# A change to a kernel

A Trainium2 kernel in Tile. Each change is traced through the code before it is run; then its result is given, and at the end why.

## The inputs

From the reference program:

~~~python
D_MODEL = 1024
BATCH = 1
SEQ = 2048
DEPTH = 2
DEC_BATCH = 8
DEC_SEQ = 4
PAST_LEN = 2048
PAGE_SIZE = 128
D_MIX = D_MODEL
HEAD_DIM = 64
ATT_WIDTH = D_MIX // 2
ATT_HEADS = ATT_WIDTH // HEAD_DIM
ATT_KV_HEADS = ATT_HEADS // 4
GROUP = ATT_HEADS // ATT_KV_HEADS
KV_WIDTH = ATT_KV_HEADS * HEAD_DIM
WINDOW = 128
ROPE_DIM = HEAD_DIM // 4
ROPE_THETA = 500000.0
DN_DK = 128
DN_DV = 128
DN_WIDTH = D_MIX - ATT_WIDTH
DN_HEADS = DN_WIDTH // DN_DV
DN_CONV_CH = DN_HEADS * (2 * DN_DK + DN_DV)
CONV_W = 4
CHUNK = 64
N_IN = 2 * ATT_WIDTH + 2 * KV_WIDTH + DN_CONV_CH + DN_WIDTH + 2 * DN_HEADS
EPS = 1e-6
kernel_name = 'hybrid_swa_sink_gated_delta_step'
F32 = jnp.float32
_drawn_inputs = setup_inputs
def setup_inputs(seed: int = 0) -> dict:
    key = jax.random.key(seed)
    ks = jax.random.split(key, 20)
    wb = min(WINDOW, PAST_LEN)
    nrm = jax.random.normal
    x_prompt = nrm(ks[0], (BATCH, SEQ, D_MODEL), F32)
    x_sample = nrm(ks[1], (DEC_BATCH, DEC_SEQ, D_MODEL), F32)
    cache_win_k = nrm(ks[2], (DEPTH, DEC_BATCH, wb, ATT_KV_HEADS, HEAD_DIM), F32)
    cache_win_v = nrm(ks[3], (DEPTH, DEC_BATCH, wb, ATT_KV_HEADS, HEAD_DIM), F32)
    state_conv = nrm(ks[4], (DEPTH, DEC_BATCH, CONV_W - 1, DN_CONV_CH), F32)
    state_delta = 0.1 * nrm(ks[5], (DEPTH, DEC_BATCH, DN_HEADS, DN_DK, DN_DV), F32)
    norm_g = 1.0 + 0.02 * nrm(ks[6], (DEPTH, D_MODEL), F32)
    w_in = nrm(ks[7], (DEPTH, D_MODEL, N_IN), F32) * (D_MODEL ** -0.5)
    q_norm_g = 1.0 + 0.02 * nrm(ks[8], (DEPTH, HEAD_DIM), F32)
    k_norm_g = 1.0 + 0.02 * nrm(ks[9], (DEPTH, HEAD_DIM), F32)
    sinks = 0.5 * nrm(ks[10], (DEPTH, ATT_HEADS), F32)
    conv_w = nrm(ks[11], (DEPTH, CONV_W, DN_CONV_CH), F32) * (CONV_W ** -0.5)
    a_log = jnp.log(jax.random.uniform(ks[12], (DEPTH, DN_HEADS), F32, 1.0, 16.0))
    dt = jnp.exp(jax.random.uniform(ks[13], (DEPTH, DN_HEADS), F32, math.log(1e-3), math.log(1e-1)))
    dt_bias = dt + jnp.log(-jnp.expm1(-dt))
    dn_norm_g = 1.0 + 0.02 * nrm(ks[14], (DEPTH, DN_DV), F32)
    w_out = nrm(ks[15], (DEPTH, D_MIX, D_MODEL), F32) * (D_MIX ** -0.5)
    return {'x_prompt': x_prompt, 'x_sample': x_sample, 'cache_win_k': cache_win_k,
            'cache_win_v': cache_win_v, 'state_conv': state_conv, 'state_delta': state_delta,
            'norm_g': norm_g, 'w_in': w_in, 'q_norm_g': q_norm_g, 'k_norm_g': k_norm_g,
            'sinks': sinks, 'conv_w': conv_w, 'a_log': a_log, 'dt_bias': dt_bias,
            'dn_norm_g': dn_norm_g, 'w_out': w_out}
def setup_inputs(seed=0):
    import zlib
    import numpy as np
    out = dict(_drawn_inputs(seed))
    spreads = {}
    factors = {'q_norm_g': 32.147, 'sinks': 200.0, 'dn_norm_g': 5.034}
    for name, (base, spread) in spreads.items():
        noise = np.random.default_rng([zlib.crc32(name.encode()), seed]).standard_normal(out[name].shape)
        drawn = base * np.exp(spread * noise) if base else spread * noise
        out[name] = __import__('jax').numpy.asarray(drawn.astype(out[name].dtype))
    for name, factor in factors.items():
        out[name] = (out[name] * factor).astype(out[name].dtype)
    return out
~~~

## The kernel

This version passes the check below. Parts that the changes do not touch are left out, as marked.

~~~python
from contextlib import ExitStack, nullcontext
from types import SimpleNamespace
import numpy as np
import concourse.bass as bass
import concourse.tile as tile
from concourse import mybir
from concourse._compat import with_exitstack
F32 = mybir.dt.float32
F32R = mybir.dt.float32r
BF16 = mybir.dt.bfloat16
I32 = mybir.dt.int32
AF = mybir.ActivationFunctionType
ALU = mybir.AluOpType
AX = mybir.AxisListType
P = 128
D = 1024
SEQ = 2048
DEPTH = 2
NB_S = 8
LS = 4
TS = NB_S * LS
PAST = 2048
HD = 64
WIN = 128
DC = 1536
EPS = 1e-6
T = 512
NG = SEQ // T
NT = T // P
W0C = 264
NEG = -1.0e30
LOG1P_C = [1.0 / (2 * n + 1) for n in range(8)]
BLOCKS = [(True, 0), (True, 1), (False, 0), (True, 2), (True, 3), (True, 4), (True, 5), (False, 1), (True, 6), (True, 7)]
Z_KQV = (W0C, W0C + 1024, W0C + 1536)
Z_AQ, Z_DG, Z_AG = W0C + 512, W0C + 2048, W0C + 2560
C_ID, C_U, C_SU, C_SL = 0, 128, 256, 384
C_END = 512
W = dict(k1=4, pre0=13, pre1=19, q0=17, q1=31, inv0=20, inv1=41, invv=-3, att0=23, att1=46, qk0=36, qk1=38, sc0=44, sc1=52, sa0=-4, sa1=17, sp0=7, sp1=26, sh0=60, shd=8, shl=10, wla=4, wraw=3, xn0=2, xn1=8, sla=3, md0=53, md1=55, ma0=45)
R3 = 3 * TS
S_COS, S_SIN, S_U, S_B, S_TRI, S_STR, S_BM = 0, 16, 32, 128, 224, 256, 288
S_END = 296
def _constants():
    i = np.arange(P)
    c = np.zeros((P, C_END), np.float32)
    c[:, C_ID:C_ID + P] = np.eye(P, dtype=np.float32)
    c[:, C_U:C_U + P] = i[:, None] <= i[None, :]
    c[:, C_SU:C_SU + P] = i[None, :] > i[:, None]
    c[:, C_SL:C_SL + P] = i[None, :] < i[:, None]
    tri = np.where(i[:, None] <= i[None, :], 0.0, NEG)
    half = 8
    inv = np.power(np.float32(500000.0), -np.arange(half, dtype=np.float32) / np.float32(half)).astype(np.float32)
    def tables(pos):
        ang = pos.astype(np.float32)[:, None] * inv[None, :]
        co, si = np.cos(ang), np.sin(ang)
        return np.concatenate([co, co], 1), np.concatenate([-si, si], 1)
    rot = np.zeros((NG, P, 2, NT, 16), np.float32)
    for b in range(SEQ // P):
        co, si = tables(b * P + i)
        rot[b // NT, :, 0, b % NT], rot[b // NT, :, 1, b % NT] = co, si
    s = np.zeros((R3, S_END), np.float32)
    t = np.arange(TS)
    co, si = tables(PAST + t % LS)
    same = (t[:, None] // LS) == (t[None, :] // LS)
    for i in range(3):
        r = slice(i * TS, (i + 1) * TS)
        s[r, S_COS:S_COS + 16] = co
        s[r, S_SIN:S_SIN + 16] = si
        for j in range(3):
            s[r, S_U + j * TS:S_U + (j + 1) * TS] = same & (t[:, None] <= t[None, :])
            s[r, S_B + j * TS:S_B + (j + 1) * TS] = same
        s[r, S_TRI:S_TRI + TS] = np.where(same & (t[:, None] <= t[None, :]), 0.0, NEG)
        s[r, S_STR:S_STR + TS] = same & (t[:, None] < t[None, :])
        s[r, S_BM:S_BM + NB_S] = (t[:, None] // LS) == np.arange(NB_S)[None, :]
    row = np.arange(P)
    b4, l = row // 32, row % 4
    m = np.full((P, 2, 160), NEG, np.float32)
    for b2 in range(2):
        m[:, b2, :WIN] = np.where(np.arange(WIN)[None, :] > l[:, None], 0.0, NEG)
        ok = ((b2 * 4 + b4)[:, None] == (t // LS)[None, :]) & ((t % LS)[None, :] <= l[:, None])
        m[:, b2, WIN:] = np.where(ok, 0.0, NEG)
# ... lines 81 to 87 left out
def run(gen):
    while True:
        try:
            next(gen)
        except StopIteration as e:
            return e.value
class Tasks:
    def __init__(self):
        self.t = []
        self.at = 0
    def add(self, gen, n, s, e):
        self.t.append([gen, n, s, e, 0])
    def step(self):
        self.at += 1
        for x in self.t:
            gen, n, s, e, done = x
            if self.at > s:
                want = n if self.at >= e else n * (self.at - s) // (e - s)
                while x[4] < want:
                    next(gen, None)
# ... lines 108 to 113 left out
def hybrid_kernel(ctx, tc, a):
    nc = tc.nc
    V, A, G, PE = nc.vector, nc.scalar, nc.gpsimd, nc.tensor
    def pool(name, bufs=1, space=None):
        kw = {} if space is None else {"space": space}
        return ctx.enter_context(tc.tile_pool(name=name, bufs=bufs, **kw))
    cp = pool("cp")
# ... lines 121 to 131 left out
    def f4(shape, dt=F32, name="f4"):
        return f4p.tile(shape, dt, tag="f4", name=name, bufs=5)
    def f2(shape, dt=F32, name="f2"):
        return f2p.tile(shape, dt, tag="f2", name=name, bufs=9)
    def g8(shape, name):
        return gp.tile(shape, F32, tag="g8", name=name, bufs=3)
    def mmt(shape):
        return ps_mm.tile(shape, F32, tag="mm", name="mm")
    def xt_(shape):
        return ps_x.tile(shape, F32, tag="x", name="px")
    def smt(shape, nm, bufs=2):
        return sm.tile(shape, F32, tag=nm, name=nm, bufs=bufs)
    dma = nc.sync.dma_start
    cst = cp.tile([P, C_END], F32, name="cst")
# ... lines 146 to 148 left out
    ones = cp.tile([P, P], F32, name="ones")
    identb = cp.tile([P, P], BF16, name="identb")
    tsb = cp.tile([P, P + 16], BF16, name="tsb")
    trib, selb = tsb[:, 0:P], tsb[:, P:]
    cs_s = cp.tile([R3, S_END], F32, name="cs_s")
    junk = cp.tile([P, P], BF16, name="junk")
    negc = cp.tile([P, 1], F32, name="negc")
    def rsqrt(out, x):
        n, m = x.shape
        t = sm.tile([P, 16], F32, tag="rs_t", name="rs_t", bufs=2)[:n, :m]
        V.tensor_scalar(t.bitcast(I32), x.bitcast(I32), 1, None, op0=ALU.logical_shift_right)
        V.tensor_scalar(out.bitcast(I32), t.bitcast(I32), -1, 0x5F3759DF, op0=ALU.mult, op1=ALU.add)
        for _ in range(3):
            V.scalar_tensor_tensor(t, out, -0.5, x, op0=ALU.mult, op1=ALU.mult)
            V.tensor_mul(t, t, out)
            V.scalar_tensor_tensor(out, t, 1.5, out, op0=ALU.add, op1=ALU.mult)
    def silu2(out, z, n, m):
        th = f2([P, m], name="th")
        A.activation(th[:n], z, AF.Tanh, scale=0.5)
        V.scalar_tensor_tensor(out, th[:n], 1.0, z, op0=ALU.add, op1=ALU.mult)
    kT = gp.tile([P, 4, (NT + 1) * P], F32R, tag="kT", name="kT", bufs=1)
    y1 = dr.tile([NG, 8, P, T], F32, name="y1")
    ys1 = dr.tile([TS, D], F32, name="ys1")
    def pieces_of(l):
        for k in range(8):
            yield a["w0"][l, :, k:k + 1, :], False
        for feat, b in BLOCKS:
            if feat:
                for i in range(4):
                    yield a["wf"][l, b, :, 2 * i:2 * i + 2, :], False
            else:
                for k in range(8):
                    yield a["wt"][l, b, :, k:k + 1, :], False
# ... lines 182 to 184 left out
    def pieces():
        for l in range(DEPTH):
            stash = []
            for gi in range(NG):
                for n, (src, out) in enumerate(pieces_of(l)):
                    if gi == 0:
                        kk, m = src.shape[1:]
                        stash.append(dr.tile([P, 2, kk, m], F32, name=f"hl{l}_{n}"))
                    yield src, stash[n], gi == 0, gi == 0 or (gi == 2 and out)
    wsrc = pieces()
    wready = []
    def fetch(first=False):
        while len(wready) < W["wla"]:
# ... lines 198 to 201 left out
            with nullcontext() if first else tc.high_priority():
                raw = None
                if whole:
                    raw = wp.tile([P, kk, m], F32, tag="raw", name="raw", bufs=W["wraw"])
                    dma(raw, src)
                hl = wp.tile([P, 2, kk, m], F32R, tag="hl", name="hl", bufs=W["wla"] + 1)
                if split:
                    A.copy(hl[:, 0], raw)
                    G.tensor_sub(hl[:, 1], raw, hl[:, 0].bitcast(F32))
                else:
                    dma(hl.bitcast(F32), half)
            wready.append([hl[:, 0], hl[:, 1], raw, False, (half, hl.bitcast(F32)) if split else None])
    def getw():
        fetch()
        w = wready.pop(0)
        if w[4]:
            dma(*w[4])
        return w
    PASSES = ((0, 0), (0, 1), (1, 0))
    tk = Tasks()
    def layer(l):
        L = SimpleNamespace(l=l)
        def lt(shape, nm, src=None):
            t = lp.tile(shape, F32, tag=nm, name=nm, bufs=1)
            if src is not None:
                dma(t, src)
            return t
        L.x_in, L.xs_in = (a["x_prompt"], a["x_sample"]) if l == 0 else (y1, ys1)
        L.y_out, L.ys_out = (y1, ys1) if l == 0 else (a["y_prompt"], a["y_sample"])
        L.g8 = smt([P, 8], "g8")
        dma(L.g8, a["norm_g"][l])
# ... lines 233 to 246 left out
        V.tensor_scalar(L.dngh, dng, 0.5, None, op0=ALU.mult)
        L.halo = lt([P, 12, 3], "halo")
        V.memset(L.halo, 0.0)
        L.S = gp.tile([P, 4, P], F32, tag="S", name="S", bufs=2)
        V.memset(L.S, 0.0)
        L.vt = None
        L.zs = dr.tile([TS, 3336], F32, name=f"zs{l}")
        L.xxs = dr.tile([NB_S, 7, DC], F32, name=f"xxs{l}")
        dma(L.xxs[:, 0:3, :], a["state_conv"][l])
        yield
    def x_norm(L, gi, out, first=False):
        xs = []
        for i in range(4):
            x = f4([P, 2, T], name="x")
            dma(x, L.x_in[gi, 2 * i:2 * i + 2].rearrange("k p t -> p k t"))
            xs += [x[:, 0], x[:, 1]]
        yield
        for k in range(8):
            sq = f2([P, T], name="xsq")
            A.activation(sq, xs[k], AF.Square)
            if k == 0:
                acc = sq
            else:
                V.tensor_add(acc, acc, sq)
            if k % 2:
# ... lines 272 to 279 left out
        R = xt_([P, T])
        for tt in range(NT):
            PE.matmul(R[:, tt * P:(tt + 1) * P], rs[:, tt:tt + 1].to_broadcast([P, P]), ident, start=True, stop=True)
        if not first:
            pr, R = R, f2([P, T], name="R")
            A.copy(R, pr)
        out += [xs, R]
        yield
    def x_scale(L, kh, x, out):
        xT = tp_.tile([P, 2, 4, T], F32R, tag="T", name="xT", bufs=2)
        out.append(xT)
        xs, R = x
        for i in range(4):
            k = 4 * kh + i
            V.scalar_tensor_tensor(xs[k], xs[k], L.g8[:, k:k + 1], R, op0=ALU.mult, op1=ALU.mult)
            A.copy(xT[:, 0, i], xs[k])
            V.tensor_sub(xT[:, 1, i], xs[k], xT[:, 0, i].bitcast(F32))
            yield
    def sx_stage(L, out):
        xst = f4([TS, D], name="xst")
        dma(xst, L.xs_in)
        yield
        ss, rs = smt([TS, 1], "sxss"), smt([TS, 1], "sxrs")
        A.activation(f2([TS, D], BF16, name="xsq"), xst, AF.Square, accum_out=ss)
# ... lines 304 to 306 left out
        V.tensor_scalar(xst, xst, rs, None, op0=ALU.mult)
        yield
        sT = wk.tile([P, 8, TS], F32, tag="sT", name="sxT", bufs=1)
        pt = xt_([P, 8, TS])
        for k in range(8):
            PE.transpose(pt[:, k, :], xst[:, k * P:(k + 1) * P], ident[:TS, :TS])
        V.tensor_mul(sT, pt, L.g8.unsqueeze(2).to_broadcast([P, 8, TS]))
        out.append(sT)
        yield
    def head_norm_rope(x, n, gain, cos, sin):
        _, aa, bb, _ = x.shape
        m = aa * bb
        xf = x.rearrange("p a b d -> p (a b) d")
        sq = f4([P, m, HD], name="sq")
        A.activation(sq[:n], xf, AF.Square)
        ss = smt([P, 16], "qss")
# ... lines 323 to 325 left out
        rsqrt(r[:n, :m], ss[:n, :m])
        V.tensor_mul(xf, xf, r[:n, :m].unsqueeze(2).to_broadcast([n, m, HD]))
        if gain is not None:
            V.tensor_mul(xf, xf, gain[:n].unsqueeze(1).to_broadcast([n, m, HD]))
        tt = f2([P, 2, 16, 16], name="rope")
        t1, t2 = (tt[:n, i, :m].rearrange("p (a b) d -> p a b d", a=aa) for i in range(2))
        V.tensor_mul(t1, x[:, :, :, 0:16], cos.unsqueeze(2).to_broadcast([n, aa, bb, 16]))
        V.tensor_mul(t2[:, :, :, 0:8], x[:, :, :, 8:16], sin[:, :, 0:8].unsqueeze(2).to_broadcast([n, aa, bb, 8]))
        V.tensor_mul(t2[:, :, :, 8:16], x[:, :, :, 0:8], sin[:, :, 8:16].unsqueeze(2).to_broadcast([n, aa, bb, 8]))
        V.tensor_add(x[:, :, :, 0:16], t1, t2)
    def gates(L, ba, n, c):
# ... lines 337 to 339 left out
        x = smt([P, c, 4], "sx")
        V.tensor_add(x[:n], ba[:n, :, 4:8], L.dtb[:n].unsqueeze(1).to_broadcast([n, c, 4]))
        u = smt([P, c, 4], "su")
        V.scalar_tensor_tensor(u[:n], x[:n], -1.0, x[:n], op0=ALU.mult, op1=ALU.max)
# ... lines 344 to 361 left out
    def delta_out(po, rq, rq2, gate, on, n):
        m = po.shape[1]
        so = smt([P, 4], "so")[:n, :m]
        for h in range(m):
            A.activation(junk[:n], po[:n, h], AF.Square, accum_out=so[:, h:h + 1])
        V.tensor_mul(so, so, rq2)
        V.tensor_scalar(so, so, EPS, None, op0=ALU.add)
        ro = smt([P, 4], "ro")[:n, :m]
        rsqrt(ro, so)
        V.tensor_mul(ro, ro, rq)
        for h in range(m):
            V.scalar_tensor_tensor(on[:n, h], po[:n, h], ro[:, h:h + 1], gate[:n, h], op0=ALU.mult, op1=ALU.mult)
    def qscale(ss, n, m):
        rq = smt([P, 16], "rq")[:n, :m]
        rsqrt(rq, ss)
        V.tensor_scalar(rq, rq, P ** -0.5, None, op0=ALU.mult)
        rq2 = smt([P, 16], "rq2")[:n, :m]
        V.scalar_tensor_tensor(rq2, rq, 1.0 / P, rq, op0=ALU.mult, op1=ALU.mult)
        return rq, rq2
    def kscale(ss, b2, n, m):
        cc = smt([P, 16], "cc")[:n, :m]
        V.reciprocal(cc, ss)
        V.scalar_tensor_tensor(cc, cc, 0.5, b2, op0=ALU.mult, op1=ALU.mult)
        sqv = smt([P, 16], "sqv")[:n, :m]
        rsqrt(sqv, ss)
        V.scalar_tensor_tensor(sqv, sqv, 0.5, ss, op0=ALU.mult, op1=ALU.mult)
        return cc, sqv
    def block(X, n, kpp, feat, consume, sg=None, every=1):
        na = n // P if feat else NT
        pss = [mmt([P, T] if feat else [P, n]) for _ in range(na)]
        for i in range(8 // kpp):
            w = getw()
# ... lines 394 to 396 left out
            for u in range(na):
                us = slice(u * P, (u + 1) * P)
                for kk in range(kpp):
                    k = kpp * i + kk
                    for q, (xh, wh) in enumerate(PASSES):
                        xx, ww = X(k)[:, xh], w[wh][:, kk]
                        lhs, rhs = (ww[:, us], xx) if feat else (xx[:, us], ww)
                        PE.matmul(pss[u], lhs, rhs, start=(k == 0 and q == 0), stop=(k == 7 and q == 2))
                if i == 8 // kpp - 1:
                    consume(u, pss[u])
            if sg is not None:
                for x in wready[:W["sla"]]:
                    sg.step(x)
            if i % every == every - 1:
                tk.step()
    class SampleProducts:
        def __init__(self, sT, blocks):
            self.gen = self.run(sT, blocks)
            next(self.gen)
        def step(self, piece):
            if not piece[3] and piece[2] is not None:
                piece[3] = True
                try:
                    self.gen.send(piece[2])
                except StopIteration:
                    pass
        def run(self, sT, blocks):
            raw = yield
            for n, kpp, consume in blocks:
# ... lines 426 to 428 left out
                for i in range(8 // kpp):
# ... lines 430 to 434 left out
                    if i == 8 // kpp - 1:
                        zt = f2([TS, n], name="zt")
                        for p in range(parts):
                            zp = zt[:, p * m:(p + 1) * m]
                            A.copy(zp, pz[TS * p:TS * p + TS])
                            if kpp == 2:
                                V.tensor_add(zp, zp, pz[TS * (2 + p):TS * (3 + p)])
                        consume(zt)
                    raw = yield
    def sample_projections(L, sT):
        zcol = [0]
        def zstore(zt):
            n = zt.shape[1]
            dma(L.zs[:, zcol[0]:zcol[0] + n], zt)
            zcol[0] += n
        return SampleProducts(sT, [(W0C, 1, zstore)] + [(256, 2, zstore) if feat else (512, 1, zstore) for feat, _ in BLOCKS])
    def group(L, gi, xT, sg):
        l, halo, convw = L.l, L.halo, L.convw
        t0, at0 = gi * T, tk.at
        g = {}
        def add(gen, n, s, e):
            tk.add(gen, n, at0 + s, at0 + e)
        def proj(n, kpp, feat, consume, every=1):
            block(lambda k: xT[k // 4][:, :, k % 4], n, kpp, feat, consume, sg, every)
        g["ba"] = smt([P, NT, 8], "ba")
        if gi > 0:
            V.tensor_copy(kT[:, :, 0:P], kT[:, :, NT * P:].bitcast(F32))
        vts = [L.vt]
        kall = f2([P, NT, 2, HD], name="kall")
        rot = smt([P, 2, NT, 16], "rot")
        dma(rot, a["const_r"][gi])
        cos, sin = rot[:, 0], rot[:, 1]
        NC = NT * 4
        cosq, sinq = smt([P, NT, 16], "cosq", 1), smt([P, NT, 16], "sinq", 1)
        def gain(s, n):
            return L.qkg[:, 1, s:s + n].unsqueeze(1).to_broadcast([P, NT, n])
        V.tensor_mul(cosq, cos, gain(0, 16))
        V.tensor_mul(sinq[:, :, 0:8], sin[:, :, 0:8], gain(8, 8))
        V.tensor_mul(sinq[:, :, 8:16], sin[:, :, 8:16], gain(0, 8))
        def kv_consume(tt, ps):
            A.copy(kall[:, tt], ps[:, 0:128])
            vt = wk.tile([P, P], F32, tag="vt", name="vt", bufs=6)
            V.tensor_copy(vt, ps[:, 128:256])
            V.tensor_copy(g["ba"][:, tt, :], ps[:, 256:264])
            vts.append(vt)
        def k_task():
            head_norm_rope(kall, P, L.qkg[:, 0], cos, sin)
            if gi == NG - 1:
                dma(a["p_win_k"][l, 0], kall[:, NT - 1])
                dma(a["p_win_v"][l, 0].rearrange("t k d -> t (k d)"), vts[NT])
# ... lines 485 to 495 left out
        def gate_task():
# ... lines 497 to 501 left out
            for i in (0, 2, 3):
                V.tensor_copy(gx[:, i, 0:NC], gf)
            pt = xt_([P, P])
            PE.matmul(pt, gx.rearrange("p a b -> p (a b)"), umat, start=True, stop=True)
            G3 = g["G3"] = sm.tile([P, P], BF16, tag="G3", name="G3", bufs=2)
# ... lines 507 to 512 left out
            yield
            pg = xt_([P, 2, NC])
            PE.matmul(pg[:, 0], umat, gf, start=True, stop=True)
            PE.matmul(pg[:, 1], ones, gf, start=True, stop=True)
            GG = smt([P, 2, NC], "GG")
            V.tensor_copy(GG, pg)
            nG = g["nG"] = smt([P, NC], "nG")
            V.tensor_scalar(nG, GG[:, 0], -1.0, None, op0=ALU.mult)
            eG = g["eG"] = smt([P, NC], "eG")
            A.activation(eG, GG[:, 0], AF.Exp)
            neG = g["neG"] = smt([P, NC], "neG")
            V.tensor_scalar(neG, eG, -1.0, None, op0=ALU.mult)
            ekd = g["ekd"] = smt([P, NC], "ekd")
            V.tensor_sub(ekd, GG[:, 1], GG[:, 0])
            A.activation(ekd, ekd, AF.Exp)
            gl = g["gl"] = smt([P, NC], "gl")
            A.activation(gl, GG[:, 1], AF.Exp)
            yield
        def q_task(qhs):
            for hb in range(2):
                head_norm_rope(qhs[hb], P, None, cosq, sinq)
                yield
            g["q"] = []
            for tt in range(NT):
                q = gp.tile([P, 4, 2, P], F32R, tag="q", name="q", bufs=5)
                pt = xt_([P, 4, P])
                for j in range(4):
                    PE.transpose(pt[:, j], qhs[j // 2][:, tt, 2 * (j % 2):2 * (j % 2) + 2, :].rearrange("p a d -> p (a d)"),
                                 ident)
                for kv in range(2):
                    r, o = (slice(HD * s, HD * s + HD) for s in (kv, 1 - kv))
                    A.copy(q[r, :, kv], pt[r])
                    V.tensor_sub(q[o, :, kv], pt[r], q[r, :, kv].bitcast(F32))
                g["q"].append(q)
                yield
        def att_task():
            g["m0"] = []
            up = supper.bitcast(I32).unsqueeze(1).to_broadcast([P, 2, P])
            def scores(tt, jp, Pt):
                head = gi == 0 and tt == 0
                c0 = P if head else 0
                sps = [xt_([P, 2, 2 * P]) for _ in range(2)]
                for jj in range(2):
# ... lines 556 to 560 left out
                for kv in range(2):
                    s = Pt[:, kv, 2 * jp:2 * jp + 2]
                    A.copy(s, sps[kv][:, :, P:])
                    V.copy_predicated(s, up, negc.unsqueeze(1).to_broadcast([P, 2, P]) if head else sps[kv][:, :, 0:P])
            def softmax(Pt):
                mx = smt([P, 2, 4], "mx")
# ... lines 567 to 584 left out
                for kv in range(2):
                    V.tensor_mul(Pt[:, kv], Pt[:, kv], rd[:, 4 * kv:4 * kv + 4].unsqueeze(2).to_broadcast([P, 4, P]))
            def turn(tt, Pt, kv, PT):
                pt = xt_([P, 4, P])
                for j in range(4):
                    PE.transpose(pt[:, j, :], Pt[:, kv, j], ident)
                for kb in range(1 if gi == 0 and tt == 0 else 0, 2):
                    ptt = PT[kv, kb] = f2([P, 4, P], name="PT")
                    V.tensor_mul(ptt, pt, (umat if kb else slower).unsqueeze(1).to_broadcast([P, 4, P]))
            def values(tt, PT):
                head = gi == 0 and tt == 0
                po = xt_([P, T])
                for kb in range(1 if head else 0, 2):
                    for kv in range(2):
                        PE.matmul(po[kv * HD:kv * HD + HD, :], vts[tt + kb][:, kv * HD:kv * HD + HD],
                                  PT[kv, kb].rearrange("p a b -> p (a b)"), start=(kb == 0 or head), stop=(kb == 1))
                if tt % 2 == 0:
                    g["m0"].append(gp.tile([P, 2, 4, P], F32, tag="q", name="m0", bufs=5))
                A.copy(g["m0"][tt // 2][:, tt % 2], po.rearrange("p (a b) -> p a b", a=4))
            last = None
            for tt in range(NT + 1):
                if tt < NT:
                    Pt = f4([P, 2, 4, P], name="Pt")
                    scores(tt, 0, Pt)
                    yield
# ... lines 610 to 622 left out
        KQ = gp.tile([P, 4, 2, T], F32, tag="KQ", name="KQ", bufs=1)
        def conv_tile(ft, ps, dest):
            A.activation(dest, ps, AF.Copy, scale=convw[:, ft, 3:4])
            for d in range(1, 4):
                w = convw[:, ft, 3 - d:4 - d]
                V.scalar_tensor_tensor(dest[:, d:], ps[:, 0:T - d], w, dest[:, d:], op0=ALU.mult, op1=ALU.add)
                V.scalar_tensor_tensor(dest[:, 0:d], halo[:, ft, 3 - d:3], w, dest[:, 0:d], op0=ALU.mult, op1=ALU.add)
            V.tensor_copy(halo[:, ft, :], ps[:, T - 3:T])
            silu2(dest, dest, P, T)
        def pre_task():
            ssk = smt([P, NC], "ssk")
            cc = g["cc"] = smt([P, NC], "cck")
            ck = smt([P, NC], "ck")
            Kd = g["Kd"] = g8([P, NT, 4, P], "Kd")
            AK = g["AK"] = gp.tile([P, NC, 2, P], F32, tag="AK", name="AK", bufs=1)
            ad = g["ad"] = dr.tile([NC, 4, 32, 32], F32, tag="ad", name="ad", bufs=2)
            for c in range(NT):
                cs = slice(c * P, (c + 1) * P)
                c4 = slice(4 * c, 4 * c + 4)
                pk = xt_([P, 4, P])
                for h in range(4):
                    PE.transpose(pk[:, h], KQ[:, h, 0, cs], ident)
                for h in range(4):
                    A.activation(junk, pk[:, h], AF.Square, accum_out=ssk[:, 4 * c + h:4 * c + h + 1])
                V.tensor_scalar(ssk[:, c4], ssk[:, c4], 4 * EPS, None, op0=ALU.add)
                V.reciprocal(cc[:, c4], ssk[:, c4])
                V.scalar_tensor_tensor(cc[:, c4], cc[:, c4], 0.5, g["b2"][:, c4], op0=ALU.mult, op1=ALU.mult)
                V.tensor_mul(ck[:, c4], cc[:, c4], g["ekd"][:, c4])
                V.tensor_mul(Kd[:, c], pk, ck[:, c4].unsqueeze(2).to_broadcast([P, 4, P]))
                pgr = xt_([P, 4, P])
                for h in range(4):
                    PE.matmul(pgr[:, h], selb[:, 4 * c + h:4 * c + h + 1].to_broadcast([P, P]), g["G3"], start=(h == 0),
                              stop=False, skip_group_check=True)
                    PE.matmul(pgr[:, h], identb, trib, start=False, stop=(h == 3), skip_group_check=True)
                for h in range(4):
                    ch = 4 * c + h
                    A.activation(AK[:, ch, 1], pgr[:, h], AF.Exp, bias=g["nG"][:, ch:ch + 1])
                yield
                pa = xt_([P, 4, P])
                for h in range(4):
                    PE.matmul(pa[:, h], KQ[:, h, 0, cs], KQ[:, h, 0, cs], start=True, stop=True)
                for h in range(4):
                    ch = 4 * c + h
                    V.scalar_tensor_tensor(AK[:, ch, 0], pa[:, h], cc[:, ch:ch + 1], AK[:, ch, 1], op0=ALU.mult,
                                           op1=ALU.mult)
                for bq in range(4):
                    b = slice(32 * bq, 32 * bq + 32)
                    dma(ad[4 * c:4 * c + 4, bq].rearrange("h j i -> j h i"), AK[b, 4 * c:4 * c + 4, 0, b])
                yield
            sqv = g["sqv"] = smt([P, NC], "sqvk")
            rsqrt(sqv, ssk)
            V.scalar_tensor_tensor(sqv, sqv, 0.5, ssk, op0=ALU.mult, op1=ALU.mult)
        def inv_task():
            AK, ad = g["AK"], g["ad"]
            nblk = NC * 4
            At = f4([P, 32, 32], name="At")
            Xh = f2([P, 32, 16], name="Xh")
            V.memset(Xh, 0.0)
            for hf in range(2):
                r = slice(nblk * hf, nblk * hf + nblk)
                dma(At[r], ad.rearrange("a b j i -> (a b) j i"))
                V.memset(Xh[r].rearrange("p a b -> p (a b)")[:, 16 * hf:512:33], 1.0)
            yield
            for j in range(31):
                n, m = 31 - j, j // 2 + 1
                E = V if j < W["invv"] else G
                pr = f2([P, n, m], name="pr")
                E.tensor_mul(pr, At[:, j, j + 1:].unsqueeze(2).to_broadcast([P, n, m]),
                             Xh[:, j, 0:m].unsqueeze(1).to_broadcast([P, n, m]))
                E.tensor_sub(Xh[:, j + 1:, 0:m], Xh[:, j + 1:, 0:m], pr)
                yield
            X = f4([nblk, 32, 32], name="X")
            for hf in range(2):
                A.copy(X[:, :, hf:32:2], Xh[nblk * hf:nblk * hf + nblk])
            xd = dr.tile([NC, 4, 32, 32], F32, tag="xd", name="xd", bufs=2)
            dma(xd.rearrange("a b i j -> (a b) i j"), X)
            Xd = f2([P, NC, 32], name="Xd")
            dma(Xd, xd.rearrange("a b i j -> (b i) a j"))
            Xc = f4([64, NC, 64], name="Xc")
            dma(Xc[0:32, :, 0:32], xd[:, 0].rearrange("a i j -> i a j"))
            dma(Xc[32:64, :, 32:64], xd[:, 1].rearrange("a i j -> i a j"))
            V.memset(Xc[0:32, :, 32:64], 0.0)
            yield
            for bq in range(4):
                b = slice(32 * bq, 32 * bq + 32)
                V.transpose(AK[b, :, 0, b], Xd[b])
            p1 = xt_([P, NC, 32])
            for ch in range(NC):
                for p in range(2):
                    r0, r1 = 64 * p, 64 * p + 32
                    PE.matmul(p1[r1:r1 + 32, ch], AK[r0:r0 + 32, ch, 0, r1:r1 + 32], Xd[r0:r0 + 32, ch], start=True,
                              stop=True, tile_position=(r0, r1))
            T1 = f2([P, NC, 32], name="T1")
            A.copy(T1[32:64], p1[32:64])
            V.tensor_copy(T1[96:128], p1[96:128])
            yield
            p2 = xt_([P, NC, 32])
            for ch in range(NC):
                for p in range(2):
                    r0, r1 = 64 * p, 64 * p + 32
                    y22 = AK[r1:r1 + 32, ch, 0, r1:r1 + 32]
                    PE.matmul(p2[r0:r0 + 32, ch], T1[r1:r1 + 32, ch], y22, start=True, stop=True, tile_position=(r1, r0))
                    if p == 0:
                        PE.matmul(p2[r1:r1 + 32, ch], y22, T1[r1:r1 + 32, ch], start=True, stop=True,
                                  tile_position=(r1, r1))
            for p in range(2):
                r0, r1 = 64 * p, 64 * p + 32
                V.tensor_scalar(AK[r0:r0 + 32, :, 0, r1:r1 + 32], p2[r0:r0 + 32], -1.0, None, op0=ALU.mult)
            A.mul(Xc[32:64, :, 0:32], p2[32:64], -1.0)
            yield
            T2 = f4([P, NC, 64], name="T2")
            def first(p3, ch, i):
                PE.matmul(p3[64:128, i], AK[0:64, ch, 0, 64:128], Xc[:, ch], start=True, stop=True, tile_position=(0, 64))
            def second(p4, ch, i):
                PE.matmul(p4[0:64, i], T2[64:128, ch], AK[64:128, ch, 0, 64:128], start=True, stop=True,
                          tile_position=(64, 0))
            nh = NC // 8
            for hf in range(nh + 1):
                p3 = xt_([P, 8, 64]) if hf < nh else None
                p4 = xt_([P, 8, 64]) if hf else None
                for i in range(8):
                    if hf:
                        second(p4, 8 * hf - 8 + i, i)
                    if hf < nh:
                        first(p3, 8 * hf + i, i)
                if hf < nh:
                    A.copy(T2[64:128, 8 * hf:8 * hf + 8], p3[64:128])
                if hf:
                    V.tensor_scalar(AK[0:64, 8 * hf - 8:8 * hf, 0, 64:128], p4[0:64], -1.0, None, op0=ALU.mult)
                yield
        def qk_task():
            AK = g["AK"]
            ssq = smt([P, NC], "ssq")
            for c in range(NT):
                cs = slice(c * P, (c + 1) * P)
# ... lines 758 to 765 left out
                for h in range(4):
                    ch = 4 * c + h
                    V.scalar_tensor_tensor(AK[:, ch, 1], pa[:, h], g["cc"][:, ch:ch + 1], AK[:, ch, 1],
                                           op0=ALU.mult, op1=ALU.mult)
                yield
            V.tensor_scalar(ssq, ssq, 4 * EPS, None, op0=ALU.add)
            g["rq"], g["rq2"] = qscale(ssq, P, NC)
        def v_consume(h, ps):
            vT = f2([P, T], name="vT")
            conv_tile(8 + h, ps, vT)
            pv = xt_([P, NT, P])
            for c in range(NT):
                PE.transpose(pv[:, c], vT[:, c * P:(c + 1) * P], ident)
            V.tensor_mul(g["vp"][:, :, h, :], pv,
                         g["sqv"].rearrange("p (c h) -> p c h", h=4)[:, :, h].unsqueeze(2).to_broadcast([P, NT, P]))
        def scan_task():
            AK, Kd, vp = g["AK"], g["Kd"], g["vp"]
            g["on"] = []
            for c in range(NT):
                S = L.S
                cs = slice(c * P, (c + 1) * P)
                c4 = slice(4 * c, 4 * c + 4)
                pks = xt_([P, 4, P])
                for h in range(4):
                    PE.matmul(pks[:, h], KQ[:, h, 0, cs], S[:, h], start=True, stop=True)
                Rr = f2([P, 4, P], name="R")
                for h in range(4):
                    V.scalar_tensor_tensor(Rr[:, h], pks[:, h], g["neG"][:, 4 * c + h:4 * c + h + 1], vp[:, c, h],
                                           op0=ALU.mult, op1=ALU.add)
                yield
                pqs = xt_([P, 4, P])
                for h in range(4):
                    PE.matmul(pqs[:, h], KQ[:, h, 1, cs], S[:, h], start=True, stop=True)
                oq = f2([P, 4, P], name="oq")
                for h in range(4):
                    A.activation(oq[:, h], pqs[:, h], AF.Copy, scale=g["eG"][:, 4 * c + h:4 * c + h + 1])
                pw = xt_([P, 4, P])
                for h in range(4):
                    PE.matmul(pw[:, h], AK[:, 4 * c + h, 0], Rr[:, h], start=True, stop=True)
                w = f2([P, 4, P], name="w")
                A.copy(w, pw)
                yield
                psu = xt_([P, 4, P])
                for h in range(4):
                    PE.matmul(psu[:, h], Kd[:, c, h], w[:, h], start=True, stop=True)
                S2 = L.S = gp.tile([P, 4, P], F32, tag="S", name="S", bufs=2)
                for h in range(4):
                    V.scalar_tensor_tensor(S2[:, h], S[:, h], g["gl"][:, 4 * c + h:4 * c + h + 1], psu[:, h],
                                           op0=ALU.mult, op1=ALU.add)
                yield
                po = xt_([P, 4, P])
                for h in range(4):
                    PE.matmul(po[:, h], AK[:, 4 * c + h, 1], w[:, h], start=True, stop=True)
                V.tensor_add(oq, oq, po)
                delta_out(oq, g["rq"][:, c4], g["rq2"][:, c4], g["dgate"][:, c].rearrange("p (h d) -> p h d", h=4), oq, P)
                g["on"].append(oq)
                yield
            if gi == NG - 1:
                dma(a["p_delta"][l, 0].rearrange("h k v -> k h v"), L.S)
        def mixd_task():
            mixD = g["mixD"] = tp_.tile([P, 2, 4, T], F32R, tag="T", name="mixD", bufs=2)
            for c in range(NT):
                pt = xt_([P, 4, P])
                for h in range(4):
                    PE.transpose(pt[:, h], g["on"][c][:, h], ident)
                dst = mixD[:, :, :, c * P:(c + 1) * P]
                A.activation(dst[:, 0], pt, AF.Copy, scale=L.dngh)
                V.scalar_tensor_tensor(dst[:, 1], pt, L.dngh, dst[:, 0].bitcast(F32), op0=ALU.mult, op1=ALU.subtract)
                yield
        def conv_state():
            ph = xt_([36, P])
            PE.transpose(ph, halo.rearrange("p a b -> p (a b)"), ident)
            hs = f2([36, P], name="hs")
            V.tensor_copy(hs, ph)
            for kind, off in ((0, 512), (1, 0), (2, 1024)):
                for h in range(4):
                    dma(a["p_conv"][l, 0][:, off + h * P:off + (h + 1) * P], hs[12 * kind + 3 * h:12 * kind + 3 * h + 3, :])
            yield
        proj(W0C, 1, False, kv_consume, 2)
        add(k_task(), 1, 4, W["k1"])
        add(gate_task(), 2, 4, 6)
        for hb in range(2):
            proj(256, 2, True, lambda u, ps: conv_tile(2 * hb + u, ps, KQ[:, 2 * hb + u, 0, :]))
        add(pre_task(), 9, W["pre0"], W["pre1"])
        qhs = [f4([P, NT, 4, HD], name="qh") for _ in range(2)]
        def q_consume(u, ps):
            for hb in range(2):
                A.copy(qhs[hb][:, u], ps[:, 256 * hb:256 * hb + 256].rearrange("p (a d) -> p a d", d=HD))
        proj(512, 1, False, q_consume)
        add(q_task(qhs), 6, W["q0"], W["q1"])
        add(inv_task(), 38, W["inv0"], W["inv1"])
        add(att_task(), 20, W["att0"], W["att1"])
        for hb in range(2):
            proj(256, 2, True, lambda u, ps: conv_tile(4 + 2 * hb + u, ps, KQ[:, 2 * hb + u, 1, :]))
        add(qk_task(), 4, W["qk0"], W["qk1"])
        g["vp"] = g8([P, NT, 4, P], "vp")
        for hb in range(2):
            proj(256, 2, True, lambda u, ps: v_consume(2 * hb + u, ps))
        if gi == NG - 1:
            add(conv_state(), 1, 38, 40)
        g["dgate"] = g8([P, NT, 4 * P], "dgate")
        add(scan_task(), 16, W["sc0"], W["sc1"])
        add(mixd_task(), 4, W["md0"], W["md1"])
        proj(512, 1, False, lambda u, ps: silu2(g["dgate"][:, u], ps, P, T))
        gts = {}
        def ag_consume(j, ps):
            gt = gts[j] = f2([P, T], name="gt")
            silu2(gt, ps, P, T)
        def mixa_task():
            mixA = g["mixA"] = tp_.tile([P, 2, 4, T], F32R, tag="T", name="mixA", bufs=2)
            for j in range(4):
                for hf in range(2):
                    cs = slice(hf * T // 2, (hf + 1) * T // 2)
                    m, gt = g["m0"][hf][:, :, j], gts[j][:, cs].rearrange("p (a b) -> p a b", a=2)
                    hi, lo = (mixA[:, s, j, cs].rearrange("p (a b) -> p a b", a=2) for s in range(2))
                    V.tensor_mul(m, m, gt)
                    A.copy(hi, m)
                    G.tensor_sub(lo, m, hi.bitcast(F32))
                if j == 1:
                    yield
            yield
        add(mixa_task(), 2, W["ma0"], 52)
        for hb in range(2):
            proj(256, 2, True, lambda u, ps: ag_consume(2 * hb + u, ps))
        L.vt = vts[NT]
        return g
    def out_proj(L, gi, g, smT):
        sg = None
        if smT is not None:
            yts = [f2([TS, T], name="yt") for _ in range(2)]
            for cb in range(2):
                dma(yts[cb], L.xs_in[:, cb * T:(cb + 1) * T])
            def sconsume(cb):
                def f(zt):
                    V.tensor_add(yts[cb], yts[cb], zt)
                    dma(L.ys_out[:, cb * T:(cb + 1) * T], yts[cb])
                return f
            sg = SampleProducts(smT, [(T, 1, sconsume(cb)) for cb in range(2)])
        for cb in range(2):
            xr = [f2([P, T], name="xr") for _ in range(4)]
            for u in range(4):
                dma(xr[u], L.x_in[gi, 4 * cb + u])
            def consume(u, ps):
                V.tensor_add(xr[u], ps, xr[u])
                dma(L.y_out[gi, 4 * cb + u], xr[u])
            block(lambda k: g["mixD" if k > 3 else "mixA"][:, :, k % 4], T, 1, True, consume, sg)
    us, bs = cs_s[:TS, S_U:S_U + R3], cs_s[:TS, S_B:S_B + R3]
    BM = cs_s[:, S_BM:S_BM + NB_S]
    def s1(shape, nm):
        return smt(shape, nm, 1)
    def sample_att(L):
        l, zs, n = L.l, L.zs, TS
        smT = L.smT = wk.tile([P, 8, TS], F32, tag="sT", name="smT", bufs=1)
        mask = f2([P, 2, 160], name="mask")
        dma(mask, a["const_m"])
        qk = f4([n, 10, HD], name="qks")
        dma(qk[:, 0:2, :], zs[:, 0:128].rearrange("t (a d) -> t a d", d=HD))
        dma(qk[:, 2:10, :], zs[:, Z_AQ:Z_AQ + 512].rearrange("t (a d) -> t a d", d=HD))
# ... lines 924 to 926 left out
        for i, part in ((0, qk[:, 0:2]), (1, qk[:, 2:10])):
            head_norm_rope(part.unsqueeze(1), n, L.qkg[:, i], cs_s[:n, S_COS:S_COS + 16].unsqueeze(1),
                           cs_s[:n, S_SIN:S_SIN + 16].unsqueeze(1))
            yield
        for src, dst, new in ((a["cache_win_k"], a["s_win_k"], qk[:n, 0:2, :]),
                              (a["cache_win_v"], a["s_win_v"], vn.rearrange("t (a d) -> t a d", d=HD))):
            dma(dst[l, :, 0:WIN - LS], src[l, :, LS:WIN])
            for b in range(NB_S):
                dma(dst[l, b, WIN - LS:WIN], new[b * LS:(b + 1) * LS])
        kc = f4([P, NB_S, P], name="kc")
        dma(kc, a["cache_win_k"][l].rearrange("b t k d -> t b (k d)"))
        vc = f4([P, NB_S, P], name="vc")
        dma(vc, a["cache_win_v"][l].rearrange("b t k d -> t b (k d)"))
        pt = xt_([P, 5, n])
# ... lines 941 to 950 left out
        yield
        kcT = f4([P, NB_S, P], name="kcT")
        for hb in range(2):
            pt = xt_([P, 4, P])
            for b in range(4):
                PE.transpose(pt[:, b], kc[:, 4 * hb + b], ident)
            A.copy(kcT[:, 4 * hb:4 * hb + 4], pt)
        yield
        pS = xt_([P, 2, 256])
# ... lines 960 to 967 left out
        V.tensor_reduce(nm, Ps, axis=AX.X, op=ALU.max)
        V.tensor_scalar(nm, nm, -0.125, L.nsink_s, op0=ALU.mult, op1=ALU.min)
        es = s1([P, 2], "ses")
        V.tensor_scalar(es, nm, L.sink_s, None, op0=ALU.add)
# ... lines 972 to 976 left out
        V.tensor_scalar(den, den, 2.0, None, op0=ALU.mult)
# ... lines 978 to 986 left out
        PsT = f2([P, 2, P], name="PsT")
        A.copy(PsT, pt)
        PnT = f2([n, 2, P], name="PnT")
        V.tensor_copy(PnT, pt2)
# ... lines 991 to 1019 left out
    def sample_pre(L):
# ... lines 1021 to 1028 left out
        for kind, off in kinds:
# ... lines 1030 to 1043 left out
            ys = wk.tile([P, 4, n], F32, tag="skqv", name="skqv", bufs=3)
# ... lines 1045 to 1056 left out
        GG = s1([R3, 2, 4], "sGG")
# ... lines 1058 to 1067 left out
        gb = s1([n, 4, NB_S], "sgb")
        V.tensor_mul(gb, gf[:n].unsqueeze(2).to_broadcast([n, 4, NB_S]), BM[:n].unsqueeze(1).to_broadcast([n, 4, NB_S]))
        pgl = xt_([P, 4 * NB_S])
        PE.matmul(pgl, ones[:n, :], gb.rearrange("p a b -> p (a b)"), start=True, stop=True)
# ... lines 1072 to 1074 left out
        for h in range(4):
            PE.matmul(pgr[:, h], gf[:n, h:h + 1].to_broadcast([n, n]), us[:, 0:n], start=True, stop=True)
        dec = L.dec = s1([n, 4, n], "sdec")
        V.tensor_add(dec, pgr, cs_s[:n, S_TRI:S_TRI + n].unsqueeze(1).to_broadcast([n, 4, n]))
        for h in range(4):
            A.activation(dec[:, h], dec[:, h], AF.Exp, bias=nG[:n, h:h + 1])
# ... lines 1081 to 1083 left out
        for i in range(2):
            sq = f2([P, 4, 3, n], name="ssq")
            A.activation(sq, L.kqv[i].unsqueeze(2).to_broadcast([P, 4, 3, n]), AF.Square)
            for h in range(4):
                PE.matmul(pss[:, i, h:h + 1], sq[:, h].rearrange("p a b -> p (a b)"), ones[:, 0:1], start=True, stop=True)
# ... lines 1089 to 1100 left out
    def sample_head(L, h):
# ... lines 1102 to 1105 left out
        r, o = hw[:, 0], hw[:n, 3:4]
        S0 = f4([P, NB_S, P], name="S0")
        dma(S0, a["state_delta"][l, :, h].rearrange("b k v -> k b v"))
        dg = f2([n, P], name="dgs")
# ... lines 1110 to 1117 left out
        for i in range(2):
            V.scalar_tensor_tensor(AKs[:, i], pa[:, i].unsqueeze(1).to_broadcast([n, 3, n]), L.scc[:n, hs],
                                   L.dec[:, h].unsqueeze(1).to_broadcast([n, 3, n]), op0=ALU.mult, op1=ALU.mult)
        V.tensor_mul(AKs[:, 0], AKs[:, 0], cs_s[:n, S_STR:S_STR + n].unsqueeze(1).to_broadcast([n, 3, n]))
        kq = f2([P, NB_S, 32], name="kq")
        G.memset(kq, 0.0)
        for i, y in enumerate((kT, qT)):
            V.tensor_copy(kq[:, :, LS * i:LS * i + LS], y.rearrange("p (b l) -> p b l", l=LS))
        kv3 = f2([P, 2, 3, n], name="kv3")
        A.copy(kv3[:, 0], kT.unsqueeze(1).to_broadcast([P, 3, n]))
        A.copy(kv3[:, 1], vT.unsqueeze(1).to_broadcast([P, 3, n]))
        yield
        pkq = xt_([P, 2, P])
# ... lines 1131 to 1133 left out
        kqs = f2([P, 2, P], name="kqs")
        A.copy(kqs, pkq)
        yield
        pt = xt_([P, 3, P])
# ... lines 1138 to 1147 left out
        kd3 = wk.tile([R3, P], F32R, tag="kd3", name="kd3", bufs=1)
# ... lines 1149 to 1162 left out
        w3 = wk.tile([R3, P], F32R, tag="w3", name="w3", bufs=1)
        V.tensor_copy(w3, w)
        V.tensor_sub(w3[2 * n:3 * n], w[2 * n:3 * n], w3[2 * n:3 * n].bitcast(F32))
        wbd = f4([R3, NB_S, P], F32R, name="wbd")
        V.tensor_mul(wbd, w3.bitcast(F32).unsqueeze(1).to_broadcast([R3, NB_S, P]),
                     BM.unsqueeze(2).to_broadcast([R3, NB_S, P]))
        yield
        for hb in range(2):
# ... lines 1171 to 1186 left out
    L = next(lgen)
# ... lines 1188 to 1208 left out
    for l in range(DEPTH):
        for gi in range(NG):
# ... lines 1211 to 1232 left out
            L = Ln
_OUTS = [
# ... lines 1235 to 1268 left out
def kernel(**inputs):
# ... lines 1270 to 1273 left out
    for name, v in _layout(inputs).items():
        arrays[f"in_{name}_dram"] = v
        aps[name] = nc.dram_tensor(f"in_{name}_dram", v.shape, mybir.dt.from_np(v.dtype), kind="ExternalInput").ap()
    for i, (name, shape) in enumerate(_OUTS):
        ap = nc.dram_tensor(f"out_{i}_dram", shape, F32, kind="ExternalOutput").ap()
# ... lines 1279 to 1288 left out
~~~

## The check

Each version is built for the chip and then run in the instruction-level simulator with its race detector on. The run must end, and the outputs must be finite and agree with the reference within bounds. A version can fail by a data race, a semaphore race, a deadlock, NaN or inf, wrong values, a read of memory that it has not written, or a refusal by the build. The simulator fills memory that was never written with NaN and refuses most reads of bytes that still belong to an earlier tile. Tile gives a tile its slot at its first write; tiles of one tag take their slots in the order in which the code first writes them, while other ready work may be reordered; a deadlock over slots is found when the kernel is built. The race detector takes semaphore waits and drains, with what follows from them, as order. Queue order serves between TensorE's matmuls and transposes, except in the row-tile case below; on another engine it does not order a compute instruction's write after an earlier compute instruction's read, whatever the distance. It also counts as data races, when nothing orders them, two engines on one PSUM bank and 32-partition quadrant, reads included; two matmuls from different row tiles of one tiling mode into one bank and quadrant; and two Pool instructions in which different Q7 cores both read or both write the same 16 partitions, the cores being counted from each operand's start partition. A wait on an engine's compute instruction covers its earlier compute instructions. Most reads of SBUF or PSUM bytes last written under another tensor's name are refused, padding included.

## Change 1, to the kernel above

~~~diff
--- before.py
+++ after.py
@@ -35,7 +35,9 @@
 Z_AQ, Z_DG, Z_AG = W0C + 512, W0C + 2048, W0C + 2560
 C_ID, C_U, C_SU, C_SL = 0, 128, 256, 384
 C_END = 512
-W = dict(k1=4, pre0=13, pre1=19, q0=17, q1=31, inv0=20, inv1=41, invv=-3, att0=23, att1=46, qk0=36, qk1=38, sc0=44, sc1=52, sa0=-4, sa1=17, sp0=7, sp1=26, sh0=60, shd=8, shl=10, wla=4, wraw=3, xn0=2, xn1=8, sla=3, md0=53, md1=55, ma0=45)
+W = dict(k1=4, pre0=13, pre1=19, q0=17, q1=30, ir0=20, ir1=((32,) + (27,) * 3), iv0=(36, 31, 31, 31), iv1=(41, 36, 36, 36), att0=23, att1=47,
+         qk0=29, qk1=35, sc0=(41, 40, 40, 40), sc1=52, sa0=-4, sa1=30, sp0=20, sp1=50, sh0=58, shd=11, shl=13, wla=4, wraw=3, xn0=2, xn1=8, sla=3,
+         md0=53, md1=55, ma0=45)
 R3 = 3 * TS
 S_COS, S_SIN, S_U, S_B, S_TRI, S_STR, S_BM = 0, 16, 32, 128, 224, 256, 288
 S_END = 296
@@ -672,9 +674,9 @@
             sqv = g["sqv"] = smt([P, NC], "sqvk")
             rsqrt(sqv, ssk)
             V.scalar_tensor_tensor(sqv, sqv, 0.5, ssk, op0=ALU.mult, op1=ALU.mult)
-        def inv_task():
-            AK, ad = g["AK"], g["ad"]
-            nblk = NC * 4
+        nblk = NC * 4
+        def inv_rows():
+            ad = g["ad"]
             At = f4([P, 32, 32], name="At")
             Xh = f2([P, 32, 16], name="Xh")
             V.memset(Xh, 0.0)
@@ -685,15 +687,17 @@
             yield
             for j in range(31):
                 n, m = 31 - j, j // 2 + 1
-                E = V if j < W["invv"] else G
                 pr = f2([P, n, m], name="pr")
-                E.tensor_mul(pr, At[:, j, j + 1:].unsqueeze(2).to_broadcast([P, n, m]),
+                G.tensor_mul(pr, At[:, j, j + 1:].unsqueeze(2).to_broadcast([P, n, m]),
                              Xh[:, j, 0:m].unsqueeze(1).to_broadcast([P, n, m]))
-                E.tensor_sub(Xh[:, j + 1:, 0:m], Xh[:, j + 1:, 0:m], pr)
+                G.tensor_sub(Xh[:, j + 1:, 0:m], Xh[:, j + 1:, 0:m], pr)
                 yield
-            X = f4([nblk, 32, 32], name="X")
+            X = g["X"] = f4([nblk, 32, 32], name="X")
             for hf in range(2):
-                A.copy(X[:, :, hf:32:2], Xh[nblk * hf:nblk * hf + nblk])
+                G.tensor_copy(X[:, :, hf:32:2], Xh[nblk * hf:nblk * hf + nblk])
+            yield
+        def inv_task():
+            AK, X = g["AK"], g["X"]
             xd = dr.tile([NC, 4, 32, 32], F32, tag="xd", name="xd", bufs=2)
             dma(xd.rearrange("a b i j -> (a b) i j"), X)
             Xd = f2([P, NC, 32], name="Xd")
@@ -853,7 +857,8 @@
                 A.copy(qhs[hb][:, u], ps[:, 256 * hb:256 * hb + 256].rearrange("p (a d) -> p a d", d=HD))
         proj(512, 1, False, q_consume)
         add(q_task(qhs), 6, W["q0"], W["q1"])
-        add(inv_task(), 38, W["inv0"], W["inv1"])
+        add(inv_rows(), 33, W["ir0"], W["ir1"][gi])
+        add(inv_task(), 6, W["iv0"][gi], W["iv1"][gi])
         add(att_task(), 20, W["att0"], W["att1"])
         for hb in range(2):
             proj(256, 2, True, lambda u, ps: conv_tile(4 + 2 * hb + u, ps, KQ[:, 2 * hb + u, 1, :]))
@@ -864,7 +869,7 @@
         if gi == NG - 1:
             add(conv_state(), 1, 38, 40)
         g["dgate"] = g8([P, NT, 4 * P], "dgate")
-        add(scan_task(), 16, W["sc0"], W["sc1"])
+        add(scan_task(), 16, W["sc0"][gi], W["sc1"])
         add(mixd_task(), 4, W["md0"], W["md1"])
         proj(512, 1, False, lambda u, ps: silu2(g["dgate"][:, u], ps, P, T))
         gts = {}
~~~

### Trace

1. The hunks in order.
 - W: `inv0/inv1` become `ir0=20`, `ir1=(32,27,27,27)`, `iv0=(36,31,31,31)`, `iv1=(41,36,36,36)`; `q1` 31→30, `att1` 46→47, `qk` 36..38→29..35, `sc0` 44→(41,40,40,40), and the sample windows `sa1`, `sp0`, `sp1`, `sh0`, `shd`, `shl` move.
 - `inv_task` is split; `inv_rows` takes `At` (f4), `Xh` (f2), `pr` (f2), and reads `g["ad"]`.
 - The row loop is always on Pool; `X` (f4) goes into `g["X"]` and is filled by `G.tensor_copy` instead of `A.copy`.
 - The remaining `inv_task` takes `AK` and `X` from `g`.
 - `add` calls: `inv_rows` with 33 steps, `inv_task` with 6, `scan_task` with `sc0[gi]`.

2. Step clock of a group. `block` calls `tk.step()` once per piece when `i % every == every - 1`. With `at0` as zero: kv has 8 pieces with every=2, ending at 4. Two K feature blocks with kpp=2 have 4 pieces each, ending at 12. `q_consume` has 8 pieces, ending at 20. Two q feature blocks end at 28, two v blocks at 36, the `dgate` block at 44, two ag blocks at 52. The constants `sc1=52` and `md0=53` agree with this.

3. Task counts. `inv_rows` yields 1 + 31 + 1 = 33 times, which matches its n. `inv_task` yields after `Xc`, after `T1`, after `Xc`'s `A.mul`, and three times in the `hf` loop (nh = 2), so 6. Both match.

4. Is `g["X"]` set before `inv_task` starts? For gi=0 the rows reach `want = 33` at 32 and `inv_task` first runs after 36. For gi≥1 the rows end at 27 and `inv_task` runs after 31. `X` is written before it is read. `g["ad"]` is set by `pre_task`, which ends at 19, and the rows start at 21. These places close.

5. `qk_task` now runs from 29 to 35. The q half of `KQ` is written by the blocks ending at 28, and the task is added after them. It needs `g["cc"]` and `AK[:, ch, 1]`, both from `pre_task` by 19. It writes only index 1 of `AK`, while inversion writes index 0. Lines 758 to 765 are left out, but no printed read precedes its write. The tail setting `g["rq"]` follows the fourth yield; the lines of `step` that would run such a tail are partly left out.

6. Does the earlier scan find its inversion results? For gi=0, `iv1` = 41 and the scan first runs after 41. For gi≥1, `iv1` = 36 and the scan first runs after 40. `inv_task` is listed before the scan in `tk.t`. `vp` is finished by the v blocks at 36. These inputs are in place.

7. Does the earlier scan find `dgate`? `add(scan_task(), 16, ...)` comes before `proj(512, 1, False, lambda u, ps: silu2(g["dgate"][:, u], ps, P, T))`, so the scan may advance while that projection is being issued. The projection runs clock 36 to 44. Its `consume` sits under `if i == 8 // kpp - 1`, so all four `dgate[:, u]` are written in the piece i=7, just before the `tk.step()` that makes the clock 44. At the steps making 37 to 43 no instruction has written `dgate`.

8. Where does the scan read it? Each chunk has four segments: `Rr` then yield, `w` then yield, `S2` then yield, then `po` with `delta_out(oq, ..., g["dgate"][:, c]...)` and yield. The fourth `next` therefore reads `dgate[:, 0]`, in `V.scalar_tensor_tensor(on[:n, h], po[:n, h], ro[:, h:h + 1], gate[:n, h], ...)`.

9. By hand, with `want = n * (at - s) // (e - s)`.
 - Before the change: s=44, e=52, at 45 want 2, at 46 want 4. The first `dgate` read is at 46, after the write in the piece ending at 44.
 - After, gi=0: s=41, e=52, divisor 11. At 42: 16//11 = 1. At 43: 32//11 = 2. At 44: 48//11 = 4. The step at 44 follows `consume` of i=7, so the write is issued first.
 - After, gi=1: s=40, e=52, divisor 12. At 41: 1. At 42: 32//12 = 2. At 43: 48//12 = 4. The third and fourth `next` run in the step of piece i=6, one piece before any `silu2` into `dgate`.
 A middle trip, the second chunk, needs want 8: 16·6/12 = 8 at 46, after the write. The last needs 16 at 52. Only chunk 0 is early, in groups 1, 2 and 3 of both layers.

10. Could dependence tracking repair the order? The read is traced before the write, so no earlier writer of this tile exists to wait for; the later `silu2` would become a write after that read. `g["dgate"] = g8(...)` is a fresh tile per group on tag g8 with 3 slots, and a tile gets its slot only at its first write. So the read meets bytes that this tile has never written, or that belong to an earlier `g8` tile.

11. The Pool copy. For hf=1 it reads `Xh[64:128]` and writes `X[0:64]`. Counted from the operand's start, core 0 reads partitions 64..79. The row loop's instructions use core 4 there; the copy's read-after-write on `Xh` makes it wait for the last `tensor_sub`. A later 128-partition Pool instruction, such as `G.tensor_sub(hl[:, 1], raw, ...)` in `fetch` during gi=0, shows no printed wait on the copy, while its core 4 reads partitions 64..79. The Trainium skill's GPSIMD reference states that consecutive Pool instructions are not a barrier between cores. This is a possible data race, dependent on how waits fall.

12. f4 slots. `X` is held longer, beside `qhs`, `At` and `Pt`, with 5 slots. In the printed group alone, around clock 30 there are two `qhs`, `X` and two `Pt`, which is five. The sample tasks' f4 lifetimes are partly left out, so no total is formed.

13. Weighing. The `dgate` read ahead of its write is fixed by the arithmetic of the clock in every group from gi=1 on and needs no particular schedule. The Pool overlap and a slot cycle are only possible. A refusal while building, on the unslotted read, is a smaller alternative. The forecast is a read of memory not written by its tile.

Verdict before the run: it reads memory that it has not written, or goes out of bounds (chance of passing: 5 in 100).

### Result

The version read memory that it had not written, or went out of bounds.

~~~text
RuntimeError: Attempt to read data for sbuf tensor dgate_5552 (id: 644) accessed memory that's potentially conflicting with
  - dgate_2207 (line 139, id: 273)
~~~

## Trying a fix

Step 9 found it: `dgate_5552` is the later tile read at 43 before its write; `dgate_2207`, from line 139 (the `return` in `g8`), is the earlier tile still holding those bytes. The repair must delay only the start from 40; group 0's 41 suffices for all groups.

~~~diff
--- before.py
+++ after.py
@@ -37,5 +37,5 @@
 C_END = 512
 W = dict(k1=4, pre0=13, pre1=19, q0=17, q1=30, ir0=20, ir1=((32,) + (27,) * 3), iv0=(36, 31, 31, 31), iv1=(41, 36, 36, 36), att0=23, att1=47,
-         qk0=29, qk1=35, sc0=(41, 40, 40, 40), sc1=52, sa0=-4, sa1=30, sp0=20, sp1=50, sh0=58, shd=11, shl=13, wla=4, wraw=3, xn0=2, xn1=8, sla=3,
+         qk0=29, qk1=35, sc0=(41, 41, 41, 41), sc1=52, sa0=-4, sa1=30, sp0=20, sp1=50, sh0=58, shd=11, shl=13, wla=4, wraw=3, xn0=2, xn1=8, sla=3,
          md0=53, md1=55, ma0=45)
 R3 = 3 * TS
~~~

With start 41, the scan's want is 16·2//11 = 2 at 43 and 16·3//11 = 4 at 44, after all four `silu2` writes. Inversion still ends before it. The tile counts stay; the failing version passed its build, so a slot deadlock is less likely. The main risk is the unordered Pool copy of `Xh[64:128]` in step 11, which the refusal may have hidden. That leaves the outcome about even. Chance of passing: 52 in 100.

The patched version passed the check.

The run confirms that starting at 41 clears the refusal and that no second fault shows in the check; on a chip the patched version was not run. The patch cures the order and gives up one clock of earlier scan start in groups 1 to 3. The check counts two Q7 cores that read the same 16 partitions as a data race and reported none, so the run does not bear out the word "unordered" for the Pool copy of `Xh[64:128]`.

## Why change 1 failed

The rule that decides is the check's: most reads of bytes last written under another tile's name are refused, this `V.scalar_tensor_tensor` read of `dgate` among them. Before the change `sc0=44` put the first read of `dgate` at 46, two clocks after the last `silu2` into `dgate`.

A chip would be harmed (not run): the code issues the gating before the new gate is written, so chunk 0 is multiplied by stale gates.

The trace in hindsight. The trace's forecast was right, and step 9 decided it, with steps 7 and 8. Recounted, the clock (4, 12, 20, 28, 36, 44, 52), the 33 and 6 yields and the second chunk's 8 at 46 hold.

The patched version keeps step 11's Pool copy of `Xh[64:128]`, and the race that step 11 called possible did not show in that build. Two cores that both read or both write the same 16 partitions remain a real hazard on a chip when no wait or drain parts them.

Step 12 formed no total for f4, since the sample lifetimes are partly left out; the patched version keeps those lines and builds. Step 5 rested partly on left-out lines of `qk_task` and `step`.

To carry over. When the window or the step count of a paced task changes, compute from `n * (at - s) // (e - s)` the clock of its first read of each tile, and check that the code issues the write of that tile before it, in an earlier step or earlier in the same one.
